# Re-placement of the split-weight slots, the cross-attention K weight units and the K/Q projection buffers in SBUF

A Trainium2 kernel in raw Bass, reviewed for correctness before it was run.

## The reference

~~~python
import math
import jax, jax.numpy as jnp
from jax import lax
import numpy as np
D_MODEL = 1024
BATCH = 1
SEQ = 512
DEPTH = 2
N_MEM = 256
D_MIX = D_MODEL
D_DIFF = D_MIX // 2
N_DIFF_HEADS = 4
DIFF_V_DIM = D_DIFF // N_DIFF_HEADS
DIFF_QK_DIM = DIFF_V_DIM // 2
ROPE_DIM = DIFF_QK_DIM // 4
ROPE_THETA = 500000.0
D_GMLP = D_MIX - D_DIFF
N_GMLP_GROUPS = 4
GMLP_GROUP_DIM = D_GMLP // N_GMLP_GROUPS
CHUNK = 128
Q_BLOCK = 128
N_CROSS_HEADS = 4
CROSS_HEAD_DIM = D_MODEL // N_CROSS_HEADS
D_FF = ((8 * D_MODEL // 3 + 255) // 256) * 256
D_IN = 3 * D_DIFF + 2 * D_GMLP
NORM_EPS = 1e-6
NEG_INF = -1e30
kernel_name = 'hybrid_diffattn_gmlp_macaron'
def rms_norm(x, g):
    xf = x.astype(jnp.float32)
    y = xf * lax.rsqrt(jnp.mean(xf * xf, axis=-1, keepdims=True) + NORM_EPS)
    return (y * g.astype(jnp.float32)).astype(x.dtype)
def layer_norm(x, g, b):
    xf = x.astype(jnp.float32)
    mu = jnp.mean(xf, axis=-1, keepdims=True)
    xc = xf - mu
    y = xc * lax.rsqrt(jnp.mean(xc * xc, axis=-1, keepdims=True) + NORM_EPS)
    return (y * g.astype(jnp.float32) + b.astype(jnp.float32)).astype(x.dtype)
def swiglu(x, wgu, wd):
    gate, up = jnp.split(x @ wgu, 2, axis=-1)
    return (jax.nn.silu(gate) * up) @ wd
def rope_tables(positions):
    inv_freq = 1.0 / (ROPE_THETA ** (jnp.arange(0, ROPE_DIM, 2, dtype=jnp.float32) / ROPE_DIM))
    ang = positions.astype(jnp.float32)[..., None] * inv_freq
    return jnp.cos(ang), jnp.sin(ang)
def partial_rope(t, cos, sin):
    c = cos[:, :, None, None, :].astype(t.dtype)
    s = sin[:, :, None, None, :].astype(t.dtype)
    half = ROPE_DIM // 2
    t1 = t[..., :half]
    t2 = t[..., half:ROPE_DIM]
    return jnp.concatenate([t1 * c - t2 * s, t2 * c + t1 * s, t[..., ROPE_DIM:]], axis=-1)
def diff_attention(q, k, v, lam):
    b, s = q.shape[0], q.shape[1]
    nb = s // Q_BLOCK
    k1 = k[..., 0, :].transpose(0, 2, 1, 3)
    k2 = k[..., 1, :].transpose(0, 2, 1, 3)
    vh = v.transpose(0, 2, 1, 3)
    qb = (q * (DIFF_QK_DIM ** -0.5)).reshape(b, nb, Q_BLOCK, N_DIFF_HEADS, 2, DIFF_QK_DIM)
    qb = qb.transpose(1, 0, 3, 4, 2, 5)
    key_pos = jnp.arange(s)
    lam32 = lam.astype(jnp.float32)
    def one_block(args):
        qblk, start = args
        q_pos = start + jnp.arange(Q_BLOCK)
        causal = key_pos[None, :] <= q_pos[:, None]
        s1 = jnp.einsum('bhqd,bhkd->bhqk', qblk[:, :, 0], k1).astype(jnp.float32)
        s2 = jnp.einsum('bhqd,bhkd->bhqk', qblk[:, :, 1], k2).astype(jnp.float32)
        p1 = jax.nn.softmax(jnp.where(causal, s1, NEG_INF), axis=-1)
        p2 = jax.nn.softmax(jnp.where(causal, s2, NEG_INF), axis=-1)
        w = (p1 - lam32 * p2).astype(vh.dtype)
        return jnp.einsum('bhqk,bhkd->bhqd', w, vh)
    out = lax.map(one_block, (qb, jnp.arange(nb) * Q_BLOCK))
    return out.transpose(1, 0, 3, 2, 4).reshape(b, s, N_DIFF_HEADS, DIFF_V_DIM)
def chunked_spatial_gating(u, v, ws, bs, ln_g, ln_b):
    b, s = u.shape[0], u.shape[1]
    vn = layer_norm(v, ln_g, ln_b)
    vc = vn.reshape(b, s // CHUNK, CHUNK, N_GMLP_GROUPS, GMLP_GROUP_DIM)
    causal = jnp.tril(jnp.ones((CHUNK, CHUNK), dtype=bool))
    w = jnp.where(causal[None], ws, 0)
    mixed = jnp.einsum('gts,bnsgc->bntgc', w, vc) + bs.T[None, None, :, :, None]
    return (u * mixed.reshape(b, s, N_GMLP_GROUPS, GMLP_GROUP_DIM)).reshape(b, s, D_GMLP)
def cross_attention(hn, mem_n, wq, wkv, wo):
    b, s = hn.shape[0], hn.shape[1]
    m = mem_n.shape[1]
    q = (hn @ wq).reshape(b, s, N_CROSS_HEADS, CROSS_HEAD_DIM)
    kv = (mem_n @ wkv).reshape(b, m, 2, N_CROSS_HEADS, CROSS_HEAD_DIM)
    sc = jnp.einsum('bshd,bmhd->bhsm', q, kv[:, :, 0]).astype(jnp.float32) * (CROSS_HEAD_DIM ** -0.5)
    p = jax.nn.softmax(sc, axis=-1).astype(hn.dtype)
    o = jnp.einsum('bhsm,bmhd->bshd', p, kv[:, :, 1]).reshape(b, s, D_MODEL)
    return o @ wo
def setup_inputs(seed: int = 0) -> dict:
    key = jax.random.key(seed)
    ks = jax.random.split(key, 32)
    f32 = jnp.float32
    def nrm(k, shape, fan_in):
        return jax.random.normal(k, shape, f32) * (fan_in ** -0.5)
    def gain(k, shape):
        return 1.0 + 0.02 * jax.random.normal(k, shape, f32)
    L = DEPTH
    return {
        'x': jax.random.normal(ks[0], (BATCH, SEQ, D_MODEL), f32),
        'mem': jax.random.normal(ks[1], (BATCH, N_MEM, D_MODEL), f32),
        'positions': jnp.broadcast_to(jnp.arange(SEQ, dtype=jnp.int32)[None, :], (BATCH, SEQ)),
        'ffn1_norm': gain(ks[2], (L, D_MODEL)),
        'ffn1_wgu': nrm(ks[3], (L, D_MODEL, 2 * D_FF), D_MODEL),
        'ffn1_wd': nrm(ks[4], (L, D_FF, D_MODEL), D_FF),
        'mix_norm': gain(ks[5], (L, D_MODEL)),
        'w_in': nrm(ks[6], (L, D_MODEL, D_IN), D_MODEL),
        'lam_q1': 0.1 * jax.random.normal(ks[7], (L, DIFF_QK_DIM), f32),
        'lam_k1': 0.1 * jax.random.normal(ks[8], (L, DIFF_QK_DIM), f32),
        'lam_q2': 0.1 * jax.random.normal(ks[9], (L, DIFF_QK_DIM), f32),
        'lam_k2': 0.1 * jax.random.normal(ks[10], (L, DIFF_QK_DIM), f32),
        'subln': gain(ks[11], (L, DIFF_V_DIM)),
        'gmlp_ln_g': gain(ks[12], (L, N_GMLP_GROUPS, GMLP_GROUP_DIM)),
        'gmlp_ln_b': 0.02 * jax.random.normal(ks[13], (L, N_GMLP_GROUPS, GMLP_GROUP_DIM), f32),
        'gmlp_ws': nrm(ks[14], (L, N_GMLP_GROUPS, CHUNK, CHUNK), CHUNK),
        'gmlp_bs': gain(ks[15], (L, N_GMLP_GROUPS, CHUNK)),
        'w_out': nrm(ks[16], (L, D_MIX, D_MODEL), D_MIX),
        'cross_norm': gain(ks[17], (L, D_MODEL)),
        'mem_norm': gain(ks[18], (L, D_MODEL)),
        'cross_wq': nrm(ks[19], (L, D_MODEL, D_MODEL), D_MODEL),
        'cross_wkv': nrm(ks[20], (L, D_MODEL, 2 * D_MODEL), D_MODEL),
        'cross_wo': nrm(ks[21], (L, D_MODEL, D_MODEL), D_MODEL),
        'ffn2_norm': gain(ks[22], (L, D_MODEL)),
        'ffn2_wgu': nrm(ks[23], (L, D_MODEL, 2 * D_FF), D_MODEL),
        'ffn2_wd': nrm(ks[24], (L, D_FF, D_MODEL), D_FF),
        'final_norm': gain(ks[25], (D_MODEL,)),
    }
def reference(x, mem, positions, ffn1_norm, ffn1_wgu, ffn1_wd, mix_norm, w_in,
              lam_q1, lam_k1, lam_q2, lam_k2, subln, gmlp_ln_g, gmlp_ln_b, gmlp_ws,
              gmlp_bs, w_out, cross_norm, mem_norm, cross_wq, cross_wkv, cross_wo,
              ffn2_norm, ffn2_wgu, ffn2_wd, final_norm):
    b, s = x.shape[0], x.shape[1]
    cos, sin = rope_tables(positions)
    h = x
    for i in range(DEPTH):
        h = h + 0.5 * swiglu(rms_norm(h, ffn1_norm[i]), ffn1_wgu[i], ffn1_wd[i])
        hn = rms_norm(h, mix_norm[i])
        proj = hn @ w_in[i]
        q, k, v, gu, gv = jnp.split(
            proj, [D_DIFF, 2 * D_DIFF, 3 * D_DIFF, 3 * D_DIFF + D_GMLP], axis=-1)
        q = partial_rope(q.reshape(b, s, N_DIFF_HEADS, 2, DIFF_QK_DIM), cos, sin)
        k = partial_rope(k.reshape(b, s, N_DIFF_HEADS, 2, DIFF_QK_DIM), cos, sin)
        v = v.reshape(b, s, N_DIFF_HEADS, DIFF_V_DIM)
        lam_init = 0.8 - 0.6 * math.exp(-0.3 * i)
        lam = (jnp.exp(jnp.sum(lam_q1[i].astype(jnp.float32) * lam_k1[i].astype(jnp.float32)))
               - jnp.exp(jnp.sum(lam_q2[i].astype(jnp.float32) * lam_k2[i].astype(jnp.float32)))
               + lam_init)
        attn = diff_attention(q, k, v, lam)
        attn = (rms_norm(attn, subln[i]) * (1.0 - lam_init)).reshape(b, s, D_DIFF)
        gu = jax.nn.gelu(gu, approximate=False).reshape(b, s, N_GMLP_GROUPS, GMLP_GROUP_DIM)
        gv = jax.nn.gelu(gv, approximate=False).reshape(b, s, N_GMLP_GROUPS, GMLP_GROUP_DIM)
        gm = chunked_spatial_gating(gu, gv, gmlp_ws[i], gmlp_bs[i], gmlp_ln_g[i], gmlp_ln_b[i])
        h = h + jnp.concatenate([attn, gm], axis=-1) @ w_out[i]
        h = h + cross_attention(rms_norm(h, cross_norm[i]), rms_norm(mem, mem_norm[i]),
                                cross_wq[i], cross_wkv[i], cross_wo[i])
        h = h + 0.5 * swiglu(rms_norm(h, ffn2_norm[i]), ffn2_wgu[i], ffn2_wd[i])
    return rms_norm(h, final_norm)
_drawn_inputs = setup_inputs
def setup_inputs(seed=0):
    import zlib
    import numpy as np
    out = dict(_drawn_inputs(seed))
    spreads = {}
    factors = {'ffn1_norm': 4.313,
     'lam_q2': 5.189,
     'subln': 4.606,
     'gmlp_ln_g': 8.0,
     'gmlp_ln_b': 8.0,
     'gmlp_bs': 5.954,
     'cross_norm': 8.0,
     'mem_norm': 8.0,
     'ffn2_norm': 6.488,
     'final_norm': 2.816}
    for name, (base, spread) in spreads.items():
        noise = np.random.default_rng([zlib.crc32(name.encode()), seed]).standard_normal(out[name].shape)
        drawn = base * np.exp(spread * noise) if base else spread * noise
        out[name] = __import__('jax').numpy.asarray(drawn.astype(out[name].dtype))
    for name, factor in factors.items():
        out[name] = (out[name] * factor).astype(out[name].dtype)
    return out
~~~

## The kernel before

This version passed the check below.

Parts that the change does not touch are left out, as marked.

~~~python
import math
from contextlib import ExitStack
import numpy as np
import concourse.bass as bass
from concourse import mybir
P = 128
D = 1024
S = 512
M = 256
LAYERS = 2
FF = 2816
KT = D // P
ST = S // P
MT = M // P
HT = FF // P
HK = HT // 2
HEADS = 4
HALF = 8
EPS = 1e-6
QK_SCALE = 64.0 ** -0.5
CROSS_SCALE = 256.0 ** -0.5
NEG = -1e30
UP1 = 0
GV = UP1 + 20
QQ = GV + 2
KK = QQ + 2
GU = KK + 2
VV = GU + 2
CK = VV + 2
CV = CK + 4
WO = CV + 4
WQ = WO + 4
CO = WQ + 4
UP2 = CO + 4
UNITS = UP2 + 20
assert UNITS % 2 == 0
STAGES = 4
BULK = 168 * 128
G_FFN1, G_FINAL, G_MIX, G_CROSS, G_FFN2, G_MEM, G_SUBLN = 0, 16, 24, 40, 56, 72, 88
HS = S // 2
FAST = 18
WHOLE = HT - FAST
CHUNKS = 8
FFN_UNITS = 20
# ... lines 45 to 57 left out
FFN_ORDER = ffn_order()
FFN_AT = {name: n for n, name in enumerate(name for name in FFN_ORDER if name[0] != "S")}
# ... lines 60 to 74 left out
def macaron_kernel(nc, x, mem, positions, ffn1_norm, ffn1_wgu, ffn1_wd, mix_norm, w_in,
# ... lines 76 to 81 left out
    ALU = mybir.AluOpType
    ACT = mybir.ActivationFunctionType
    AX = mybir.AxisListType
    ds = bass.ds
    ctx = ExitStack()
    with ctx:
        def sem(name):
            return ctx.enter_context(nc.semaphore(name))
        top = [16512]
        def sb(name, shape, dt=f32, at=None):
            size = 4 * int(np.prod(shape[1:]))
            size += -size % 32
            if at is None:
                at = top[0]
                top[0] += size
            return nc.alloc_sbuf_tensor_at(name, shape, dt, offset=at)
        ident = sb("ident", [P, P])
# ... lines 99 to 128 left out
        ang = sb("ang", [P, 3, ST, HALF])
        assert top[0] <= BULK, top[0]
        top[0] = BULK
        h = sb("h", [P, KT, S])
        hn_at = top[0]
        hn_hi = sb("hn_hi", [P, KT, S], f32r)
        hn_lo = sb("hn_lo", [P, KT, S], f32r)
        aux_at = top[0]
        mem_in = sb("mem_in", [P, MT, D])
        raw = sb("raw", [P, 2, 2048])
        w_hi_at = top[0]
        w_hi = sb("w_hi", [P, 2, 2048], f32r)
        top[0] += 256
        w_lo_at = top[0]
        w_lo = sb("w_lo", [P, 2, 2048], f32r)
        top[0] += 256
        rb = sb("rb", [P, S])
        sumsq_at = top[0]
        sumsq = sb("sumsq", [P, S])
        tmp = sb("tmp", [P, 3, S])
        sh = top[0]
        K1 = 1024
        form_hi = sb("form_hi", [P, 2048], f32r, w_hi_at + 64)
        form_lo = sb("form_lo", [P, 2048], f32r, w_lo_at + 192)
        sraw = [sb("sraw0", [P, 2048], f32, w_hi_at + 8 * K1 + 256), sb("sraw1", [P, 2048], f32, w_lo_at + 8 * K1 + 256)]
        sums = sb("sums", [P, 4, S], f32, sumsq_at)
        G = sb("G", [P, 2, S], f32, aux_at)
        U = sb("U", [P, 2, S], f32, aux_at + 4 * K1)
        tb = sb("tb", [P, 2, 2, S], f32, aux_at)
        t_hi = sb("t_hi", [P, 4, 4, HS], f32r, sh)
        t_lo = sb("t_lo", [P, 4, 4, HS], f32r, sh + 16 * K1)
        t_raw = sb("t_raw", [P, 4, 4, HS], f32, sh + 16 * K1)
        wn_hi = sb("wn_hi", [P, 1536], f32r, sh + 32 * K1)
        wn_lo = sb("wn_lo", [P, 1536], f32r, sh + 38 * K1)
        hid_hi = sb("hid_hi", [P, 5, S], f32r, sh + 44 * K1)
        hid_lo = sb("hid_lo", [P, 5, S], f32r, sh + 54 * K1)
        n3_hi = sb("n3_hi", [P, 2048], f32r, sh + 64 * K1)
        n3_lo = sb("n3_lo", [P, 2048], f32r, sh + 72 * K1)
        Gn = sb("Gn", [P, S], f32, sh + 83 * K1)
        more_hi = sb("more_hi", [P, 2, 1536], f32r, sh + 64 * K1 + 64)
        more_lo = sb("more_lo", [P, 2, 1536], f32r, sh + 76 * K1 + 192)
        assert sh + 88 * K1 + 192 <= 229344, sh + 88 * K1
        gu = sb("gu", [P, HEADS, S], f32, sh)
        wsT_hi = sb("wsT_hi", [P, HEADS, P], f32r, sh + 8 * K1)
        wsT_lo = sb("wsT_lo", [P, HEADS, P], f32r, sh + 10 * K1)
        ln_g = sb("ln_g", [P, HEADS * P], f32, sh + 12 * K1)
        ln_b = sb("ln_b", [P, HEADS * P], f32, sh + 14 * K1)
        bs_b = sb("bs_b", [P, HEADS * P], f32, sumsq_at)
        bst = sb("bst", [P, ST, HEADS, 6], f32, sh + 32 * K1)
        k_tok = sb("k_tok", [P, ST, S], f32, sh + 24 * K1)
        odd = sh + 64
        far = sh + 256
        wsr = sb("wsr", [P, HEADS, P], f32, far + 64 * K1)
        mg_hi = sb("mg_hi", [P, KT, M], f32r, odd + 16 * K1)
        mg_lo = sb("mg_lo", [P, KT, M], f32r, odd + 24 * K1 + 128)
        kc_hi = sb("kc_hi", [P, KT, M], f32r, odd)
        kc_lo = sb("kc_lo", [P, KT, M], f32r, odd + 8 * K1)
        vc_at = [(aux_at, aux_at + 4 * K1), (aux_at + 2 * K1, aux_at + 6 * K1),
                 (far + 64 * K1, far + 72 * K1), (far + 66 * K1, far + 74 * K1)]
        vc_hi = [sb(f"vc_hi{n}", [P, MT, 256], f32r, a) for n, (a, _) in enumerate(vc_at)]
        vc_lo = [sb(f"vc_lo{n}", [P, MT, 256], f32r, a) for n, (_, a) in enumerate(vc_at)]
        qT_hi = sb("qT_hi", [P, HEADS, S], f32r, far + 32 * K1)
        qT_lo = sb("qT_lo", [P, HEADS, S], f32r, far + 40 * K1)
        gm_hi = sb("gm_hi", [P, HEADS, S], f32r, far + 48 * K1)
        gm_lo = sb("gm_lo", [P, HEADS, S], f32r, far + 56 * K1)
        kT_hi = sb("kT_hi", [P, HEADS, S], f32r, far + 64 * K1)
        kT_lo = sb("kT_lo", [P, HEADS, S], f32r, far + 72 * K1)
        q_tok = sb("q_tok", [P, ST, S], f32, far + 80 * K1)
        ex = sb("ex", [P, 2, 2, S], f32, far + 80 * K1)
        v_hi = sb("v_hi", [P, ST, S], f32r, hn_at)
        v_lo = sb("v_lo", [P, ST, S], f32r, hn_at + 8 * K1)
        wT_hi = sb("wT_hi", [P, ST, S], f32r, hn_at + 16 * K1)
        wT_lo = sb("wT_lo", [P, ST, S], f32r, hn_at + 24 * K1)
        qc_hi = sb("qc_hi", [P, 2, 2, S], f32r, far + 16 * K1)
        qc_lo = sb("qc_lo", [P, 2, 2, S], f32r, far + 24 * K1)
        o_hi = sb("o_hi", [P, KT, S], f32r, far + 32 * K1)
        o_lo = sb("o_lo", [P, KT, S], f32r, far + 48 * K1)
        wc_hi = sb("wc_hi", [P, MT, S], f32r, far + 80 * K1)
        wc_lo = sb("wc_lo", [P, MT, S], f32r, far + 84 * K1)
        scaled = sb("scaled", [P, KT, S], f32, hn_at)
        x_in = sb("x_in", [P, ST, D], f32, sh)
        rows = sb("rows", [90, P], f32, sh + 28 * K1)
        lam_in = sb("lam_in", [P, 4, LAYERS * 64], f32, sh + 29 * K1)
        lam_pr = sb("lam_pr", [P, 2, LAYERS, 64], f32, sh + 31 * K1)
        pos_i = sb("pos_i", [ST, P], i32, sh + 33 * K1)
        pos_f = sb("pos_f", [ST, P], f32, sh + 34 * K1)
        o_sb = sb("o_sb", [P, ST, D], f32, sh + 16 * K1)
        FIN_BANK = (0, 2, 4, 6)
        STAT_BANK, STAT_COL = FIN_BANK[2] + 1, 3 * P
        ps = ctx.enter_context(nc.psum_tensor("ps", [P, 8, 512], f32))
# ... lines 219 to 232 left out
        x_squared = sem("x_squared")
        w_rounded = sem("w_rounded")
        w_split = sem("w_split")
        w_used = sem("w_used")
        x_turned = sem("x_turned")
# ... lines 238 to 353 left out
        CHAIN = ST * 4 + 2 * ST + ST + 16 * 3 + HEADS * 2 + 1 + 2 * HEADS
# ... lines 355 to 388 left out
        def piece(w, spare, c, p):
            tiles = len(chunk_tiles(c))
            if (c, p) == (0, 3):
                return spare[:, 4, :].rearrange("p (t c) -> p t c", c=256)
            a = quarter_at(p, tiles)
            return w[:, a:a + tiles * 256].rearrange("p (t c) -> p t c", c=256)
        def raw_quarter(u, p, tiles):
            b = (p % 2) * 256
            return raw[:, u % 2, 0:tiles * 512].rearrange("p (t c) -> p t c", c=512)[:, :, b:b + 256]
        def unit_half(w, half):
            return w[:, 0, :].rearrange("p (g c) -> p g c", g=2)[:, :, half * 512:(half + 1) * 512]
        def unit_quarter(w, n):
            return w[:, 0, :].rearrange("p (g c) -> p g c", g=2)[:, :, n * 256:(n + 1) * 256]
        def n3_half(w, half):
            return w.rearrange("p (g c) -> p g c", g=2)[:, :, half * 512:(half + 1) * 512]
        block = ctx.enter_context(nc.Block())
        @block.sync
        def _(sp):
            def load(L, u, i, per, parts):
                assert len(parts) == 2
                sp.wait_ge(w_split, unit_no(L, u, i, per) + 1)
                for (a, k, c, src) in parts:
                    dst = raw[:, u % 2, a:a + k * c].rearrange("p (k c) -> p k c", c=c)
                    sp.dma_start(dst, src.rearrange("o (k p) c -> (o p) k c", p=P))\
                      .then_inc(w_loaded[u % 2], 16)
            def first_load():
                for n in range(4):
                    for g in range(2):
                        c = g * 1024 + n * 256
                        dst = raw[:, 0, c:c + 256].rearrange("p (k c) -> p k c", c=P)
                        src = ffn1_wgu[0, n * 256:(n + 1) * 256, g * FF:g * FF + P]
                        sp.dma_start(dst, src.rearrange("(k p) c -> p k c", p=P)).then_inc(first_loaded[n], 16)
            def load_down(L, u, tiles, half, wd):
                sp.wait_ge(w_split, unit_no(L, u) + 1)
                n = len(tiles)
                dst = raw[:, u % 2, 0:n * 512].rearrange("p (t c) -> p t c", c=512)
                for a, b in ((0, n - 1), (n - 1, n)):
                    src = wd[L, (tiles[0] + a) * P:(tiles[0] + b) * P, half * 512:(half + 1) * 512]
                    sp.dma_start(dst[:, a:b, :], src.rearrange("(t p) c -> p t c", p=P)).then_inc(w_loaded[u % 2], 16)
            def ffn_loads(L, up, wgu, wd):
                F = 2 * L + (up == UP2)
# ... lines 430 to 461 left out
            for L in range(0, LAYERS):
# ... lines 463 to 467 left out
                token_loads(L, VV, w_in, 1024)
                feature_loads(L, CK, cross_wkv, 0, 8)
                feature_loads(L, WO, w_out, 0, 4)
                feature_loads(L, WQ, cross_wq, 0, 4)
# ... lines 472 to 543 left out
        def _(act):
# ... lines 545 to 553 left out
            act.dma_start(pos_i[:, :], positions[0].rearrange("(t p) -> t p", p=P)).then_inc(pos_loaded, 16)
            for n, v in enumerate([lam_q1, lam_k1, lam_q2, lam_k2]):
                act.dma_start(lam_in[:, n, :], v.rearrange("l d -> (l d)").unsqueeze(0).to_broadcast([P, LAYERS * 64]))\
                   .then_inc(lam_loaded, 16)
            def round_unit(L, u, i=0, per=2):
                n = unit_no(L, u, i, per)
                s = u % 2
                act.wait_ge(w_loaded[s], 32 * (L * (UNITS // 2) + u // 2 + (per // 2) * i + 1))
                act.wait_ge(w_used, n + 1)
                act.activation(w_hi[:, s, :], raw[:, s, :], ACT.Copy).then_inc(w_rounded, 1)
            def round_tile(no, m, gcol):
                act.wait_ge(h_ready, no)
                act.activation(hn_hi[:, slice(m, m + 1), :], h[:, slice(m, m + 1), :], ACT.Copy,
                               scale=gains[:, slice(gcol, gcol + 1)]).then_inc(hn_rounded, 1)
            def square_tile(m, b, sum_before):
                if sum_before > 0:
                    act.wait_ge(sum_ready, sum_before)
                act.activation(tmp[:, b:b + 1, :], h[:, slice(m, m + 1), :], ACT.Square).then_inc(sq_ready, 1)
            def copy_rb(n, bank):
# ... lines 573 to 579 left out
                act.activation(mask_r[down, 0, :], rb[down, P:2 * P], ACT.Copy)
                act.activation(mask_r[up, 1, :], rb[up, 2 * P:3 * P], ACT.Copy)
                act.activation(mask_r[down, 1, :], rb[down, 0:P], ACT.Copy)
                act.activation(pick_r[up, 0, up], ident[up, up], ACT.Copy)
                act.activation(pick_r[down, 0, up], ident[down, down], ACT.Copy)
                act.activation(pick_r[up, 1, down], ident[up, up], ACT.Copy)
                act.activation(pick_r[down, 1, down], ident[down, down], ACT.Copy).then_inc(setup_act, 1)
            def first_unit(n):
                act.wait_ge(first_loaded[n], 32)
                act.activation(unit_quarter(w_hi, n), unit_quarter(raw, n), ACT.Copy)\
                   .then_inc((half_rounded, half_rounded, half_rounded, w_rounded)[n], 1)
            def square_input(t):
                act.wait_ge(x_loaded[t], 16)
                if t:
                    act.wait_ge(x_squared, t)
                act.activation(tmp[:, 0:2, :], x_in[:, t, :].rearrange("p (a c) -> p a c", c=S), ACT.Square,
                               accum_out=xsq[:, t:t + 1]).then_inc(x_squared, 1)
            def copy_input(n):
                t, c = divmod(n, 2)
# ... lines 599 to 630 left out
            def ffn(L, f, up, stage, rb_no, gain, next_gain, next_unit):
                F = 2 * L + f
# ... lines 633 to 641 left out
                    for b in range(2):
                        last = act.activation(tb[:, k % 2, b, :], h[:, k + 4 * b, :], ACT.Copy,
                                              scale=gains[:, gain + k + 4 * b:gain + k + 4 * b + 1])
                    last.then_inc(t_scaled, 1)
                def pair_rounded(k):
                    act.wait_ge(t_made, F * 12 + 3 * k + 3)
                    act.activation(t_hi[:, k, :, :], t_raw[:, k, :, :], ACT.Copy).then_inc(t_rounded, 1)
                def slot_round(kind, i, slot, size):
                    u = wait_raw(kind, i)
                    act.activation(w_hi[:, slot, 0:size], raw[:, u % 2, 0:size], ACT.Copy).then_inc(w_rounded, 1)
                def whole_silu(i):
                    act.wait_ge(n_gated, whole_no(F, i))
                    act.activation(Gn[:, :], Gn[:, :], ACT.Silu).then_inc(n_silu, 1)
                def whole_hid(i):
                    act.wait_ge(n_read, whole_no(F, i))
                    act.activation(hid_hi[:, hid_slot(i), :], Gn[:, :], ACT.Copy).then_inc(hid_rounded, 1)
                def fast_silu_(q):
                    act.wait_ge(x_read, fast_no(F, q))
                    act.activation(G[:, q % 2, :], G[:, q % 2, :], ACT.Silu).then_inc(fast_silu, 1)
# ... lines 661 to 704 left out
                def third_round(half):
                    u = wait_raw("N", 3)
                    act.activation(n3_half(n3_hi, half), n3_half(raw[:, u % 2, :], half), ACT.Copy).then_inc(wn_rounded, 1)
                def down_round(c, p):
                    u = wait_raw("DA" if p < 2 else "DB", c)
# ... lines 710 to 801 left out
                act.wait_ge(second_product, step_no(F, FAST - 2, 3))
                act.activation(more_hi[:, 0, :], raw[:, u % 2, 0:1536], ACT.Copy).then_inc(w_rounded, FFN_UNITS - 3)
                fast_silu_(FAST - 1)
                down_round(CHUNKS - 1, 1)
                fast_hid(FAST - 1)
                def round_next(n):
                    u = next_unit + n
                    act.wait_ge(w_loaded[n], 32 * (L * (UNITS // 2) + u // 2 + 1))
                    if n:
                        act.wait_ge(s_split, fast_no(F, FAST - 1))
                    else:
                        act.wait_ge(first_product, step_no(F, FAST - 1, 3))
                    act.activation(w_hi[:, n, :], raw[:, n, :], ACT.Copy).then_inc(w_rounded, 1)
                act.wait_ge(second_forms, fast_no(F, FAST - 1))
                for m in range(KT):
                    if m == 2 and not final:
                        round_next(0)
                    if m == 4 and not final and f == 0:
                        round_next(1)
                    no = tile_no(L, stage, m)
                    if final:
                        act.wait_ge(h_ready, no)
# ... lines 824 to 828 left out
            for L in range(0, LAYERS):
# ... lines 830 to 910 left out
                round_mg(0)
                round_unit(L, CK)
                round_gm(2)
                round_mg(1)
                act.activation(sm[:, 0, 0:1], ident[:, 0:1], ACT.Exp)
                for t in range(ST):
# ... lines 917 to 920 left out
                    act.activation(v_hi[:, t, :], ps[:, t, :], ACT.Copy, scale=rtok[:, t:t + 1])\
                       .then_inc(v_rounded, 1)
                round_unit(L, CK + 1)
                def kv_bank(n):
                    return 1 if n == 1 else 2
# ... lines 926 to 934 left out
                def exponentials(s):
                    qb, b = s % 4, s % 2
                    N = (qb + 1) * P
# ... lines 938 to 945 left out
                def kv_high(s):
                    n = s // 2
                    act.wait_ge(w_used, used(L, CK + n))
                    act.activation(kc_hi[:, 2 * n:2 * n + 2, :] if n < 4 else vc_hi[n - 4][:, :, :],
                                   ps[:, kv_bank(n), :].rearrange("p (k c) -> p k c", c=M), ACT.Copy)\
                       .then_inc(kv_rounded, 1)
                for s in range(22):
# ... lines 953 to 960 left out
                    if s % 2 and s < 16:
                        round_unit(L, CK + s // 2 + 2)
                    if s >= 5:
                        hd, part = divmod(s - 5, 4)
# ... lines 965 to 987 left out
                def round_qc(hd):
                    b = hd % 2
                    act.wait_ge(w_used, used(L, WQ + hd))
                    act.activation(qc_hi[:, b, :, :], ps[:, 4 + 2 * b:6 + 2 * b, :], ACT.Copy).then_inc(qc_rounded, 1)
                def cross_exp(hd):
                    act.wait_ge(cnb_ready, L * 4 + hd + 1)
# ... lines 994 to 1027 left out
                for c in range(2):
                    act.activation(o_sb[:, t, c * 512:(c + 1) * 512], ps[:, FIN_BANK[t] + c, :],
                                   ACT.Copy, scale=rtok[:, t:t + 1]).then_inc(fin_ready, 1)
        @block.vector
        def _(dve):
            def split_unit(L, u, i=0, per=2):
                s = u % 2
                dve.wait_ge(w_rounded, unit_no(L, u, i, per) + 1)
                z = 2048
                dve.tensor_tensor(out=w_lo[:, s, 0:z], in0=raw[:, s, 0:z], in1=w_hi[:, s, 0:z].bitcast(f32),
                                  op=ALU.subtract).then_inc(w_split, 1)
            def split_half(L, u, half):
                s = u % 2
                if half == 0:
                    dve.wait_ge(w_rounded, unit_no(L, u) + 1)
                z = 1024
                c = slice(half * z, (half + 1) * z)
                last = dve.tensor_tensor(out=w_lo[:, s, c], in0=raw[:, s, c], in1=w_hi[:, s, c].bitcast(f32),
                                         op=ALU.subtract)
                if half == 1:
                    last.then_inc(w_split, 1)
            def add_tile(products, m, bank, factor):
                dve.wait_ge(w_used, products)
                dve.scalar_tensor_tensor(out=h[:, slice(m, m + 1), :], in0=ps[:, bank:bank + 1, :], scalar=factor,
                                         in1=h[:, slice(m, m + 1), :], op0=ALU.mult, op1=ALU.add).then_inc(h_ready, 1)
            def low_tile(no, m, gcol):
                dve.wait_ge(hn_rounded, no)
                dve.scalar_tensor_tensor(out=hn_lo[:, slice(m, m + 1), :], in0=h[:, slice(m, m + 1), :],
                                         scalar=gains[:, slice(gcol, gcol + 1)],
                                         in1=hn_hi[:, slice(m, m + 1), :].bitcast(f32),
                                         op0=ALU.mult, op1=ALU.subtract).then_inc(hn_ready, 1)
            def mean_square(n, bank, col=0):
# ... lines 1060 to 1067 left out
            setup(dve.memset(pick_r[:, :, :].bitcast(f32), 0.0))
            dve.memset(msh[:, :], 0.0).then_inc(w_split, 2)
            dve.memset(rh[:, :], 0.0).then_inc(w_used, 2)
            dve.memset(ratio[:, :], 0.0).then_inc(w_loaded[0], 32)
# ... lines 1072 to 1081 left out
                                ps[:, n % 6, :].rearrange("p (k c) -> p k c", c=P)).then_inc(h_ready, 1)
            done[0] += 1
            low_tile(1, 0, 0)
            low_tile(2, 1, 1)
            dve.wait_ge(pos_loaded, 16)
            setup(dve.tensor_copy(pos_f[:, :], pos_i[:, :]))
            low_tile(3, 2, 2)
            low_tile(4, 3, 3)
            dve.wait_ge(half_rounded, 2)
            dve.tensor_tensor(out=unit_half(w_lo, 0), in0=unit_half(raw, 0), in1=unit_half(w_hi, 0).bitcast(f32),
                              op=ALU.subtract).then_inc(half_split, 1)
            dve.wait_ge(setup_pe, 2)
            setup(dve.tensor_copy(gains[:, LAYERS * KT:], ps[:, 6, LAYERS * KT:90]))
            low_tile(5, 4, 4)
            low_tile(6, 5, 5)
            dve.wait_ge(w_rounded, 1)
            dve.tensor_tensor(out=unit_half(w_lo, 1), in0=unit_half(raw, 1), in1=unit_half(w_hi, 1).bitcast(f32),
                              op=ALU.subtract).then_inc(w_split, 1)
            low_tile(7, 6, 6)
            low_tile(8, 7, 7)
            dve.wait_ge(x_squared, ST)
            dve.tensor_scalar(msq[:, :], xsq[:, :], 1.0 / D, EPS, ALU.mult, ALU.add).then_inc(ms_ready, 1)
            dve.wait_ge(setup_pe, 3)
            setup(dve.tensor_copy(pos_t[:, :], ps[:, 7, LAYERS * KT:LAYERS * KT + ST]))
            dve.wait_ge(lam_loaded, 16 * 4)
            for n in range(2):
# ... lines 1108 to 1140 left out
            def ffn(L, f, up, stage, stat_no, next_gain, next_unit):
                F = 2 * L + f
# ... lines 1143 to 1153 left out
                    dve.wait_ge(t_made, no + 2)
                    dve.tensor_tensor(out=t[3], in0=t[1], in1=b[2], op=ALU.add).then_inc(t_made, 1)
                def pair_low(k):
                    dve.wait_ge(t_rounded, F * 4 + k + 1)
                    dve.tensor_tensor(out=t_lo[:, k, :, :], in0=t_raw[:, k, :, :], in1=t_hi[:, k, :, :].bitcast(f32),
                                      op=ALU.subtract).then_inc(t_ready, 1)
                def slot_low(n, kind, i, slot, size):
                    u = up + FFN_AT[kind, i]
                    dve.wait_ge(w_rounded, base + n)
                    dve.tensor_tensor(out=w_lo[:, slot, 0:size], in0=raw[:, u % 2, 0:size],
                                      in1=w_hi[:, slot, 0:size].bitcast(f32), op=ALU.subtract).then_inc(w_split, 1)
                def banks(i):
                    return 2 * min(i, 3)
                def whole_gate(i):
                    if i < 3:
                        dve.wait_ge(w_used, base + i + 3)
                    else:
                        dve.wait_ge(n_done, F + 1)
                    if i:
                        dve.wait_ge(hid_ready, hid_no(F, i - 1))
# ... lines 1174 to 1250 left out
                def third_split(half):
                    u = up + FFN_AT["N", 3]
                    dve.wait_ge(wn_rounded, wn_rounded_no(F, 1 + half))
                    dve.tensor_tensor(out=n3_half(n3_lo, half), in0=n3_half(raw[:, u % 2, :], half),
                                      in1=n3_half(n3_hi, half).bitcast(f32), op=ALU.subtract)\
                       .then_inc((wn_ready, w_split)[half], 1)
                def down_split(c, p):
                    u = up + FFN_AT["DA" if p < 2 else "DB", c]
                    dve.wait_ge(wn_rounded, wn_rounded_no(F, 3 + 4 * c + p))
                    dve.tensor_tensor(out=piece(wn_lo, hid_lo, c, p), in0=raw_quarter(u, p, len(chunk_tiles(c))),
                                      in1=piece(wn_hi, hid_hi, c, p).bitcast(f32), op=ALU.subtract)\
                       .then_inc((wn_ready, w_split)[p % 2], 2 if (c, p) == (CHUNKS - 1, 1) else 1)
                def add_part(c, m):
                    dve.wait_ge(d_done, d_no(F, c, m))
# ... lines 1265 to 1440 left out
                down_split(CHUNKS - 1, 0)
                dve.wait_ge(w_rounded, base + FFN_UNITS)
                u = up + FFN_UNITS - 1
                dve.tensor_tensor(out=more_lo[:, 0, :], in0=raw[:, u % 2, 0:1536], in1=more_hi[:, 0, :].bitcast(f32),
# ... lines 1445 to 1482 left out
            for L in range(0, LAYERS):
# ... lines 1484 to 1617 left out
                def maxima(s):
                    qb, b = s % 4, s % 2
                    N = (qb + 1) * P
# ... lines 1621 to 1631 left out
                def attn_weights(s):
                    hd, qb, b = s // 4, s % 4, s % 2
                    N = (qb + 1) * P
# ... lines 1635 to 1649 left out
                for s in range(22):
# ... lines 1651 to 1663 left out
                    if 1 <= s <= 17:
                        split_half(L, CK + s // 2 + 1, s % 2)
                    if s % 2 and s < 16:
                        kv_low(s)
                    if s < 16:
                        attn_weights(s)
                    if s == 0:
                        low_gm(3)
                        split_half(L, CK + 1, 0)
                    if s >= 5:
                        hd, part = divmod(s - 5, 4)
# ... lines 1675 to 1702 left out
                def low_qc(hd):
                    b = hd % 2
                    dve.wait_ge(qc_rounded, L * 4 + hd + 1)
                    dve.tensor_tensor(out=qc_lo[:, b, :, :], in0=ps[:, 4 + 2 * b:6 + 2 * b, :],
                                      in1=qc_hi[:, b, :, :].bitcast(f32), op=ALU.subtract).then_inc(qc_ready, 1)
                def cross_max(hd):
                    dve.wait_ge(csc_done, L * 4 + hd + 1)
# ... lines 1710 to 1754 left out
        @block.tensor
        def _(pe):
            def product(dst, a_hi, a_lo, b_hi, b_lo, start, stop):
                pe.matmul(dst, a_hi, b_hi, start=start, stop=False)
                pe.matmul(dst, a_hi, b_lo, start=False, stop=False)
                return pe.matmul(dst, a_lo, b_hi, start=False, stop=stop)
            def wait_unit(L, u, i=0, per=2):
                pe.wait_ge(w_split, unit_no(L, u, i, per) + 3)
            def wtile(u, a, n=P):
                return w_hi[:, u % 2, a:a + n], w_lo[:, u % 2, a:a + n]
            def token_sums(sum_no_, bank):
                pe.wait_ge(sum_ready, sum_no_)
                for t in range(ST):
                    last = pe.matmul(ps[:, bank, t:t + 1], sumsq[:, t * P:(t + 1) * P], ones[:, 0:1],
                                     start=True, stop=True)
                last.then_inc(stat_done, 1)
            def broadcast(values, bank, done_sem):
                for t in range(ST):
                    last = pe.transpose(ps[:, bank, t * P:(t + 1) * P], values[:, t:t + 1].to_broadcast([P, P]),
# ... lines 1774 to 1801 left out
            def ffn(L, f, up, stage):
                F = 2 * L + f
# ... lines 1804 to 1806 left out
                def wait_split(kind, i):
                    pe.wait_ge(w_split, base + FFN_AT[kind, i] + 3)
                def whole_unit(i, hook=None, waits=False):
                    in_halves = start_of_all and i == 0
                    if in_halves:
                        for k in range(4):
                            if k % 2 == 0:
                                pe.wait_ge(half_rounded, k // 2 + 1)
                            pe.wait_ge(hn_ready, hn_no(L, stage, k))
                            for g in range(2):
                                a = g * 1024 + k * P
                                pe.matmul(ps[:, g, :], w_hi[:, 0, a:a + P], hn_hi[:, k, :], start=k == 0, stop=False)
                                pe.matmul(ps[:, g, :], w_hi[:, 0, a:a + P], hn_lo[:, k, :], start=False, stop=False)
                        pe.wait_ge(half_split, 1)
                        for k in range(4):
                            for g in range(2):
                                a = g * 1024 + k * P
                                pe.matmul(ps[:, g, :], w_lo[:, 0, a:a + P], hn_hi[:, k, :], start=False, stop=False)
                        pe.wait_ge(setup_dve, HALF + 3)
                        pe.transpose(ps[:, 7, LAYERS * KT:LAYERS * KT + ST], pos_f[:, :], ident[0:ST, 0:ST])\
                          .then_inc(setup_pe, 1)
                    else:
                        wait_split("N", i)
                    for k in range(4 if in_halves else 0, KT):
                        if waits:
                            pe.wait_ge(hn_ready, hn_no(L, stage, k))
                        if hook and k in hook:
                            hook[k]()
                        if in_halves and k == 4:
                            wait_split("N", i)
                        for g in range(2):
                            a = g * 1024 + k * P
                            last = product(ps[:, 2 * i + g, :], w_hi[:, i % 2, a:a + P], w_lo[:, i % 2, a:a + P],
                                           hn_hi[:, k, :], hn_lo[:, k, :], k == 0, k == KT - 1)
                    last.then_inc(w_used, 1)
                def send_rb():
                    pe.wait_ge(r_ready, L * 4 + (1 if f == 0 else 4))
                    broadcast(rtok, 6 if start_of_all else 7, rb_done)
                def third_unit():
                    pe.wait_ge(wn_ready, wn_no(F, 1))
                    pe.wait_ge(rb_ready, L * 3 + (1 if f == 0 else 3))
                    pe.wait_ge(n_read, whole_no(F, 0))
                    for k in range(KT):
                        if k == 4:
                            wait_split("N", 3)
                        for g in range(2):
                            a = g * 1024 + k * P
                            last = product(ps[:, 6 + g, :], n3_hi[:, a:a + P], n3_lo[:, a:a + P],
                                           hn_hi[:, k, :], hn_lo[:, k, :], k == 0, k == KT - 1)
                    last.then_inc(n_done, 1)
                def down_tile(bank, t, weights, first, stop):
                    b = hid_slot(t)
                    return product(ps[:, bank, :], weights[0], weights[1], hid_hi[:, b, :], hid_lo[:, b, :], first, stop)
                def first_chunk():
                    pe.wait_ge(hid_ready, hid_no(F, 1))
# ... lines 1862 to 1946 left out
                def fast_part(dst, a, form, src, start):
                    for k in range(4):
                        a_hi, a_lo = (w[:, a + k * P:a + (k + 1) * P] for w in form)
                        b_hi, b_lo = src(k)
                        pe.matmul(dst, a_hi, b_hi, start=start and k == 0, stop=False, skip_group_check=not start)
                        pe.matmul(dst, a_hi, b_lo, start=False, stop=False, skip_group_check=not start)
                        last = pe.matmul(dst, a_lo, b_hi, start=False, stop=k == 3, skip_group_check=not start)
                    return last
                def fast_step(q, *parts):
                    b = q % 2
                    X, W, Y = ps[:, pair(q), 0:HS], ps[:, pair(q) + 1, 0:HS], ps[:, pair(q) + 1, HS:S]
# ... lines 1958 to 1973 left out
                    if 2 in parts:
                        pe.wait_ge(first_forms, 2 * fast_no(F, q))
                        pe.wait_ge(g0_read, fast_no(F, q))
                        if q == 0:
                            pe.wait_ge(t_ready, F * 4 + 4)
                        fast_part(X, 1536, form, mixed(1), False).then_inc(first_product, 1)
                    if 3 in parts:
                        fast_part(W, 1024, form, mixed(2), True).then_inc(first_product, 1)
                    if 4 in parts:
                        pe.wait_ge(second_forms, fast_no(F, q))
                        pe.wait_ge(b_copied, fast_no(F, q))
                        fast_part(X, 512, more, mixed(0), False).then_inc(second_product, 1)
                    if 5 in parts:
                        pe.wait_ge(c_copied, fast_no(F, q))
                        fast_part(X, 0, more, block(1, 1), False).then_inc(second_product, 1)
                    if 6 in parts:
                        pe.wait_ge(s_split, fast_no(F, q))
                        pe.wait_ge(u1_read, fast_no(F, q))
                        fast_part(W, 1024, more, mixed(3), False).then_inc(second_product, 1)
                def sum_tokens():
                    token_sums((L * STAGES + stage) * 9, 6)
# ... lines 1995 to 2051 left out
            for L in range(0, LAYERS):
# ... lines 2053 to 2059 left out
                for s in range(2):
                    token_unit(L, QQ + s, s, 4, ST, hn_hi, hn_lo, wait=after_ms)
                for s in range(2):
                    token_unit(L, KK + s, s, 0, ST, hn_hi, hn_lo,
# ... lines 2064 to 2156 left out
                def cross_kv(s):
                    n, c = s // 2, s % 2
                    if c == 0:
                        wait_unit(L, CK + n)
                        if n >= 2:
                            pe.wait_ge(kv_ready, L * 8 + (1 if n == 2 else n))
# ... lines 2163 to 2175 left out
                for s in range(19):
                    late = s % 4 == 1 and s > 1
                    if s < 16:
                        hd, qb, b = s // 4, s % 4, s % 2
                        N = (qb + 1) * P
# ... lines 2181 to 2329 left out
_INS = ['x', 'mem', 'positions', 'ffn1_norm', 'ffn1_wgu', 'ffn1_wd', 'mix_norm', 'w_in', 'lam_q1', 'lam_k1',
        'lam_q2', 'lam_k2', 'subln', 'gmlp_ln_g', 'gmlp_ln_b', 'gmlp_ws', 'gmlp_bs', 'w_out', 'cross_norm',
        'mem_norm', 'cross_wq', 'cross_wkv', 'cross_wo', 'ffn2_norm', 'ffn2_wgu', 'ffn2_wd', 'final_norm']
def kernel(**inputs):
# ... lines 2334 to 2339 left out
    for name in _INS:
        a = _np.ascontiguousarray(inputs[name])
        arrays[f"in_{name}_dram"] = a
        args.append(nc.dram_tensor(f"in_{name}_dram", a.shape, _mybir.dt.from_np(a.dtype), kind="ExternalInput").ap())
    args.append(nc.dram_tensor("out_dram", (1, S, D), _mybir.dt.float32, kind="ExternalOutput").ap())
# ... lines 2345 to 2348 left out
~~~

## The change

The two slots of the rounded and residual weights become separate tensors 8448 bytes apart, so that a second pair, `wk_hi` and `wk_lo`, can sit in the same space at offsets of 64 and 192 bytes. The four cross-attention K units use that pair, and `unit_hi` and `unit_lo` choose by unit number. `kc_hi` and `kc_lo` move to the plain base `sh`, and `qc_hi` and `qc_lo` move onto the offset addresses of `mg_hi` and `mg_lo`. The stationary operands of the K projection and of the cross scores then start at the same kind of offset as the other stationary buffers, with the arithmetic and the semaphores unchanged.

~~~diff
--- before.py
+++ after.py
@@ -136,19 +136,21 @@
         aux_at = top[0]
         mem_in = sb("mem_in", [P, MT, D])
         raw = sb("raw", [P, 2, 2048])
         w_hi_at = top[0]
-        w_hi = sb("w_hi", [P, 2, 2048], f32r)
-        top[0] += 256
+        w_hi = [sb(f"w_hi{n}", [P, 2048], f32r, w_hi_at + n * 8448) for n in range(2)]
+        top[0] += 2 * 8192 + 256
         w_lo_at = top[0]
-        w_lo = sb("w_lo", [P, 2, 2048], f32r)
-        top[0] += 256
+        w_lo = [sb(f"w_lo{n}", [P, 2048], f32r, w_lo_at + n * 8448) for n in range(2)]
+        top[0] += 2 * 8192 + 256
         rb = sb("rb", [P, S])
         sumsq_at = top[0]
         sumsq = sb("sumsq", [P, S])
         tmp = sb("tmp", [P, 3, S])
         sh = top[0]
         K1 = 1024
+        wk_hi = [sb(f"wk_hi{n}", [P, 2048], f32r, w_hi_at + 64 + n * 8192) for n in range(2)]
+        wk_lo = [sb(f"wk_lo{n}", [P, 2048], f32r, w_lo_at + 192 + n * 8192) for n in range(2)]
         form_hi = sb("form_hi", [P, 2048], f32r, w_hi_at + 64)
         form_lo = sb("form_lo", [P, 2048], f32r, w_lo_at + 192)
         sraw = [sb("sraw0", [P, 2048], f32, w_hi_at + 8 * K1 + 256), sb("sraw1", [P, 2048], f32, w_lo_at + 8 * K1 + 256)]
         sums = sb("sums", [P, 4, S], f32, sumsq_at)
@@ -180,10 +182,10 @@
         far = sh + 256
         wsr = sb("wsr", [P, HEADS, P], f32, far + 64 * K1)
         mg_hi = sb("mg_hi", [P, KT, M], f32r, odd + 16 * K1)
         mg_lo = sb("mg_lo", [P, KT, M], f32r, odd + 24 * K1 + 128)
-        kc_hi = sb("kc_hi", [P, KT, M], f32r, odd)
-        kc_lo = sb("kc_lo", [P, KT, M], f32r, odd + 8 * K1)
+        kc_hi = sb("kc_hi", [P, KT, M], f32r, sh)
+        kc_lo = sb("kc_lo", [P, KT, M], f32r, sh + 8 * K1)
         vc_at = [(aux_at, aux_at + 4 * K1), (aux_at + 2 * K1, aux_at + 6 * K1),
                  (far + 64 * K1, far + 72 * K1), (far + 66 * K1, far + 74 * K1)]
         vc_hi = [sb(f"vc_hi{n}", [P, MT, 256], f32r, a) for n, (a, _) in enumerate(vc_at)]
         vc_lo = [sb(f"vc_lo{n}", [P, MT, 256], f32r, a) for n, (_, a) in enumerate(vc_at)]
@@ -198,10 +200,10 @@
         v_hi = sb("v_hi", [P, ST, S], f32r, hn_at)
         v_lo = sb("v_lo", [P, ST, S], f32r, hn_at + 8 * K1)
         wT_hi = sb("wT_hi", [P, ST, S], f32r, hn_at + 16 * K1)
         wT_lo = sb("wT_lo", [P, ST, S], f32r, hn_at + 24 * K1)
-        qc_hi = sb("qc_hi", [P, 2, 2, S], f32r, far + 16 * K1)
-        qc_lo = sb("qc_lo", [P, 2, 2, S], f32r, far + 24 * K1)
+        qc_hi = sb("qc_hi", [P, 2, 2, S], f32r, odd + 16 * K1)
+        qc_lo = sb("qc_lo", [P, 2, 2, S], f32r, odd + 24 * K1 + 128)
         o_hi = sb("o_hi", [P, KT, S], f32r, far + 32 * K1)
         o_lo = sb("o_lo", [P, KT, S], f32r, far + 48 * K1)
         wc_hi = sb("wc_hi", [P, MT, S], f32r, far + 80 * K1)
         wc_lo = sb("wc_lo", [P, MT, S], f32r, far + 84 * K1)
@@ -394,12 +396,16 @@
             return w[:, a:a + tiles * 256].rearrange("p (t c) -> p t c", c=256)
         def raw_quarter(u, p, tiles):
             b = (p % 2) * 256
             return raw[:, u % 2, 0:tiles * 512].rearrange("p (t c) -> p t c", c=512)[:, :, b:b + 256]
+        def unit_hi(u):
+            return (wk_hi if CK <= u < CK + 4 else w_hi)[u % 2]
+        def unit_lo(u):
+            return (wk_lo if CK <= u < CK + 4 else w_lo)[u % 2]
         def unit_half(w, half):
-            return w[:, 0, :].rearrange("p (g c) -> p g c", g=2)[:, :, half * 512:(half + 1) * 512]
+            return w.rearrange("p (g c) -> p g c", g=2)[:, :, half * 512:(half + 1) * 512]
         def unit_quarter(w, n):
-            return w[:, 0, :].rearrange("p (g c) -> p g c", g=2)[:, :, n * 256:(n + 1) * 256]
+            return w.rearrange("p (g c) -> p g c", g=2)[:, :, n * 256:(n + 1) * 256]
         def n3_half(w, half):
             return w.rearrange("p (g c) -> p g c", g=2)[:, :, half * 512:(half + 1) * 512]
         block = ctx.enter_context(nc.Block())
         @block.sync
@@ -559,9 +565,9 @@
                 n = unit_no(L, u, i, per)
                 s = u % 2
                 act.wait_ge(w_loaded[s], 32 * (L * (UNITS // 2) + u // 2 + (per // 2) * i + 1))
                 act.wait_ge(w_used, n + 1)
-                act.activation(w_hi[:, s, :], raw[:, s, :], ACT.Copy).then_inc(w_rounded, 1)
+                act.activation(unit_hi(u)[:, :], raw[:, s, :], ACT.Copy).then_inc(w_rounded, 1)
             def round_tile(no, m, gcol):
                 act.wait_ge(h_ready, no)
                 act.activation(hn_hi[:, slice(m, m + 1), :], h[:, slice(m, m + 1), :], ACT.Copy,
                                scale=gains[:, slice(gcol, gcol + 1)]).then_inc(hn_rounded, 1)
@@ -585,9 +591,9 @@
                 act.activation(pick_r[up, 1, down], ident[up, up], ACT.Copy)
                 act.activation(pick_r[down, 1, down], ident[down, down], ACT.Copy).then_inc(setup_act, 1)
             def first_unit(n):
                 act.wait_ge(first_loaded[n], 32)
-                act.activation(unit_quarter(w_hi, n), unit_quarter(raw, n), ACT.Copy)\
+                act.activation(unit_quarter(w_hi[0], n), unit_quarter(raw[:, 0, :], n), ACT.Copy)\
                    .then_inc((half_rounded, half_rounded, half_rounded, w_rounded)[n], 1)
             def square_input(t):
                 act.wait_ge(x_loaded[t], 16)
                 if t:
@@ -647,9 +653,9 @@
                     act.wait_ge(t_made, F * 12 + 3 * k + 3)
                     act.activation(t_hi[:, k, :, :], t_raw[:, k, :, :], ACT.Copy).then_inc(t_rounded, 1)
                 def slot_round(kind, i, slot, size):
                     u = wait_raw(kind, i)
-                    act.activation(w_hi[:, slot, 0:size], raw[:, u % 2, 0:size], ACT.Copy).then_inc(w_rounded, 1)
+                    act.activation(w_hi[slot][:, 0:size], raw[:, u % 2, 0:size], ACT.Copy).then_inc(w_rounded, 1)
                 def whole_silu(i):
                     act.wait_ge(n_gated, whole_no(F, i))
                     act.activation(Gn[:, :], Gn[:, :], ACT.Silu).then_inc(n_silu, 1)
                 def whole_hid(i):
@@ -810,9 +816,9 @@
                     if n:
                         act.wait_ge(s_split, fast_no(F, FAST - 1))
                     else:
                         act.wait_ge(first_product, step_no(F, FAST - 1, 3))
-                    act.activation(w_hi[:, n, :], raw[:, n, :], ACT.Copy).then_inc(w_rounded, 1)
+                    act.activation(w_hi[n][:, :], raw[:, n, :], ACT.Copy).then_inc(w_rounded, 1)
                 act.wait_ge(second_forms, fast_no(F, FAST - 1))
                 for m in range(KT):
                     if m == 2 and not final:
                         round_next(0)
@@ -1033,17 +1039,17 @@
             def split_unit(L, u, i=0, per=2):
                 s = u % 2
                 dve.wait_ge(w_rounded, unit_no(L, u, i, per) + 1)
                 z = 2048
-                dve.tensor_tensor(out=w_lo[:, s, 0:z], in0=raw[:, s, 0:z], in1=w_hi[:, s, 0:z].bitcast(f32),
+                dve.tensor_tensor(out=unit_lo(u)[:, 0:z], in0=raw[:, s, 0:z], in1=unit_hi(u)[:, 0:z].bitcast(f32),
                                   op=ALU.subtract).then_inc(w_split, 1)
             def split_half(L, u, half):
                 s = u % 2
                 if half == 0:
                     dve.wait_ge(w_rounded, unit_no(L, u) + 1)
                 z = 1024
                 c = slice(half * z, (half + 1) * z)
-                last = dve.tensor_tensor(out=w_lo[:, s, c], in0=raw[:, s, c], in1=w_hi[:, s, c].bitcast(f32),
+                last = dve.tensor_tensor(out=unit_lo(u)[:, c], in0=raw[:, s, c], in1=unit_hi(u)[:, c].bitcast(f32),
                                          op=ALU.subtract)
                 if half == 1:
                     last.then_inc(w_split, 1)
             def add_tile(products, m, bank, factor):
@@ -1087,16 +1093,16 @@
             setup(dve.tensor_copy(pos_f[:, :], pos_i[:, :]))
             low_tile(3, 2, 2)
             low_tile(4, 3, 3)
             dve.wait_ge(half_rounded, 2)
-            dve.tensor_tensor(out=unit_half(w_lo, 0), in0=unit_half(raw, 0), in1=unit_half(w_hi, 0).bitcast(f32),
+            dve.tensor_tensor(out=unit_half(w_lo[0], 0), in0=unit_half(raw[:, 0, :], 0), in1=unit_half(w_hi[0], 0).bitcast(f32),
                               op=ALU.subtract).then_inc(half_split, 1)
             dve.wait_ge(setup_pe, 2)
             setup(dve.tensor_copy(gains[:, LAYERS * KT:], ps[:, 6, LAYERS * KT:90]))
             low_tile(5, 4, 4)
             low_tile(6, 5, 5)
             dve.wait_ge(w_rounded, 1)
-            dve.tensor_tensor(out=unit_half(w_lo, 1), in0=unit_half(raw, 1), in1=unit_half(w_hi, 1).bitcast(f32),
+            dve.tensor_tensor(out=unit_half(w_lo[0], 1), in0=unit_half(raw[:, 0, :], 1), in1=unit_half(w_hi[0], 1).bitcast(f32),
                               op=ALU.subtract).then_inc(w_split, 1)
             low_tile(7, 6, 6)
             low_tile(8, 7, 7)
             dve.wait_ge(x_squared, ST)
@@ -1159,10 +1165,10 @@
                                       op=ALU.subtract).then_inc(t_ready, 1)
                 def slot_low(n, kind, i, slot, size):
                     u = up + FFN_AT[kind, i]
                     dve.wait_ge(w_rounded, base + n)
-                    dve.tensor_tensor(out=w_lo[:, slot, 0:size], in0=raw[:, u % 2, 0:size],
-                                      in1=w_hi[:, slot, 0:size].bitcast(f32), op=ALU.subtract).then_inc(w_split, 1)
+                    dve.tensor_tensor(out=w_lo[slot][:, 0:size], in0=raw[:, u % 2, 0:size],
+                                      in1=w_hi[slot][:, 0:size].bitcast(f32), op=ALU.subtract).then_inc(w_split, 1)
                 def banks(i):
                     return 2 * min(i, 3)
                 def whole_gate(i):
                     if i < 3:
@@ -1760,9 +1766,9 @@
                 return pe.matmul(dst, a_lo, b_hi, start=False, stop=stop)
             def wait_unit(L, u, i=0, per=2):
                 pe.wait_ge(w_split, unit_no(L, u, i, per) + 3)
             def wtile(u, a, n=P):
-                return w_hi[:, u % 2, a:a + n], w_lo[:, u % 2, a:a + n]
+                return unit_hi(u)[:, a:a + n], unit_lo(u)[:, a:a + n]
             def token_sums(sum_no_, bank):
                 pe.wait_ge(sum_ready, sum_no_)
                 for t in range(ST):
                     last = pe.matmul(ps[:, bank, t:t + 1], sumsq[:, t * P:(t + 1) * P], ones[:, 0:1],
@@ -1814,15 +1820,15 @@
                                 pe.wait_ge(half_rounded, k // 2 + 1)
                             pe.wait_ge(hn_ready, hn_no(L, stage, k))
                             for g in range(2):
                                 a = g * 1024 + k * P
-                                pe.matmul(ps[:, g, :], w_hi[:, 0, a:a + P], hn_hi[:, k, :], start=k == 0, stop=False)
-                                pe.matmul(ps[:, g, :], w_hi[:, 0, a:a + P], hn_lo[:, k, :], start=False, stop=False)
+                                pe.matmul(ps[:, g, :], w_hi[0][:, a:a + P], hn_hi[:, k, :], start=k == 0, stop=False)
+                                pe.matmul(ps[:, g, :], w_hi[0][:, a:a + P], hn_lo[:, k, :], start=False, stop=False)
                         pe.wait_ge(half_split, 1)
                         for k in range(4):
                             for g in range(2):
                                 a = g * 1024 + k * P
-                                pe.matmul(ps[:, g, :], w_lo[:, 0, a:a + P], hn_hi[:, k, :], start=False, stop=False)
+                                pe.matmul(ps[:, g, :], w_lo[0][:, a:a + P], hn_hi[:, k, :], start=False, stop=False)
                         pe.wait_ge(setup_dve, HALF + 3)
                         pe.transpose(ps[:, 7, LAYERS * KT:LAYERS * KT + ST], pos_f[:, :], ident[0:ST, 0:ST])\
                           .then_inc(setup_pe, 1)
                     else:
@@ -1835,9 +1841,9 @@
                         if in_halves and k == 4:
                             wait_split("N", i)
                         for g in range(2):
                             a = g * 1024 + k * P
-                            last = product(ps[:, 2 * i + g, :], w_hi[:, i % 2, a:a + P], w_lo[:, i % 2, a:a + P],
+                            last = product(ps[:, 2 * i + g, :], w_hi[i % 2][:, a:a + P], w_lo[i % 2][:, a:a + P],
                                            hn_hi[:, k, :], hn_lo[:, k, :], k == 0, k == KT - 1)
                     last.then_inc(w_used, 1)
                 def send_rb():
                     pe.wait_ge(r_ready, L * 4 + (1 if f == 0 else 4))
~~~

## The check

The check is the build for the chip, then a run in the instruction-level simulator with its race detector on. The run must end, and the outputs must be finite and agree with the reference within bounds. The ways it can end:

A. it passes
B. a data race: two accesses to the same memory (SBUF, PSUM or DRAM) that nothing orders, a PSUM bank conflict among them
C. a semaphore race: a wait that different increments can meet, or an increment or clear that is not ordered with a wait and can change what the wait sees
D. deadlock or hang: instructions wait on each other for ever, whether the build finds the cycle, the simulator stops, or the run times out
E. NaN or inf turns up in an output or on the way
F. wrong values: finite, but they differ from the reference by more than the check allows
G. a read of memory that was never written or still holds another tile's data, or an access out of bounds
H. the build refuses the kernel: no space, an operand or instruction that the hardware rules do not allow, or a check of the builder such as low-precision accumulation
I. the chip stops the program with an error

## The review, before the run

The change moves addresses only. No wait, increment or loop bound changes, so the risks are new overlaps and an access that still uses the old form.

**Total space.** `w_hi` and its pad took 16384 + 256 bytes. The new `top[0] += 2 * 8192 + 256` is the same 16640, so `w_lo_at`, `rb`, `sumsq_at` and `sh` do not move and the capacity assert is unaffected.

**Weight slots, relative to `w_hi_at`.**
- `w_hi[0]` is [0, 8192) and `w_hi[1]` is [8448, 16640).
- `wk_hi[0]` is [64, 8256) and `wk_hi[1]` is [8256, 16448).
- Slot 0 of either kind ends by 8256, and slot 1 of either kind starts at or after 8256.

**The same, relative to `w_lo_at`.** `wk_lo[0]` is [192, 8384), `wk_lo[1]` is [8384, 16576) and `w_lo[1]` is [8448, 16640). The parities are disjoint here too, and nothing reaches `rb` at 16640.

**Transitions.** CK = 30, CV = 34 and WO = 38.
- VV+1 (`w_hi[1]`) is beside CK (`wk_hi[0]`), and CK+3 (`wk_hi[1]`) is beside CV (`w_hi[0]`). Both pairs are disjoint.
- Same-parity reuse still has `act.wait_ge(w_used, n + 1)`. With the initial increment of 2, that means units through n-2 have been consumed.
- The residual write follows `w_rounded`, so it inherits that order.

**Overlap with FFN buffers.**
- `form_hi` is [64, 8256), now clear of `w_hi[1]`. The old slot 1 overlapped its last 64 bytes.
- `sraw0` and `w_hi[1]` now coincide, as do `sraw1` and `w_lo[1]`.
- The newly shared bytes are the last 256 of each `sraw`, or 64 columns. A reader that works in 128-column blocks already touched the old slot when reading that block. Old block j met `sraw` blocks j-1 and j, and new block j meets only j.
- `round_next(1)` keeps its `s_split` wait.

**`kc`, relative to `sh`.** `kc_hi` is [0, 8192) and `kc_lo` is [8192, 16384).
- Chunk n of `kc_hi` now covers exactly head n of `gu`. Before, it also hit the first 64 bytes of head n+1.
- The newly covered bytes [0, 64) belong to head 0, whose other bytes chunk 0 already covered.
- `kc_lo` chunks fall on `wsT_hi`, `wsT_lo`, `ln_g` and `ln_b` one for one, again a narrower overlap.
- `t_hi` is written in the FFN after cross attention.

**`qc`.** `qc_hi` is [16448, 24640) and `qc_lo` is [24768, 32960), exactly the ranges of `mg_hi` and `mg_lo`.
- `round_qc` waits for `used(L, WQ + hd)`. The WQ products come after every K and V unit in unit order, so the reads of `mg` are finished.
- `kc_lo` ends 64 bytes below, and `o_hi` and `qT_hi` start at 33024, above.
- The two `b` halves stay disjoint.

**Shapes, dtypes, alignment.** `unit_half` and `unit_quarter` now take 2-D `[P, 2048]` views, and every visible caller passes `w_hi[0]`, `w_lo[0]` or `raw[:, 0, :]`. `n3_half` already uses the same rearrange on a plain tensor. All offsets are multiples of 32, which meets the element-size start rule on the Trainium skill's SBUF page. Every new f32r tensor is written as f32r by the same ACT and DVE instructions. Values and PSUM use are unchanged.

**Least trusted place.** The left-out body of `cross_kv` must obtain its weights through `wtile(CK + n, ...)`. If it passed a bare `n`, parity would once have sufficed, but now the PE would read `w_hi` while ACT wrote `wk_hi`. A leftover three-index `w_hi[:, s, ...]` would fail on a list while the kernel is built. The visible `wait_unit(L, CK + n)` and `split_half(L, CK + s // 2 + 1, ...)` use true unit numbers. Every visible direct access is converted, including the `in_halves` path and `slot_low`.

Chances: A 0.84, B 0.06, C 0.01, D 0.01, E 0.01, F 0.03, G 0.01, H 0.03, I 0.00.

Forecast: A

## The result

The version passed the check. It also gave the right result on a Trainium2 chip.

## Why

The change moves buffers in SBUF and leaves every wait and increment as it was. It needs each new byte range to meet only accesses that the old waits already order, and every engine to take a unit from the same tensor. The check passed and the chip's result was right. What follows is the reading of the code that fits this.

**Unit slots.** Offsets here are from `w_hi_at`.
- `w_hi[0]` is [0, 8192), `w_hi[1]` is [8448, 16640), `wk_hi[0]` is [64, 8256) and `wk_hi[1]` is [8256, 16448).
- From `w_lo_at`, `wk_lo[0]` ends at 8384, where `wk_lo[1]` starts, and `w_lo[1]` starts at 8448.
- Slot 0 of either pair shares no byte with slot 1 of either pair. That matters because the rounding of one unit may run beside the products of the unit before it.
- For the same parity, `act.wait_ge(w_used, n + 1)`, with the initial `.then_inc(w_used, 2)`, leaves n-1 completed units. Units up to n-2 have therefore been consumed.
- This covers the changes of tensor at CK (unit 30) and at CV (unit 34). The residual follows through `w_rounded`.

**What a small slip would have cost (not run).**
- Had `w_hi[1]` stayed at 8192, `wk_hi[0]` would have covered its first 64 bytes. The same mistake on the residual side would have shared 192 bytes. Unit VV+1 and unit CK could then have been in flight on the same bytes, and `w_used` does not separate adjacent units.
- Had `wk_*` used the step of 8448 as well, `wk_hi[1]` would have ended at 16704, inside `w_lo[0]`. `wk_lo[1]` would have ended at 16832, inside `rb`.

**One choice for all engines.** `round_unit`, `split_unit`, `split_half` and `wtile` all take the tensor from `unit_hi(u)` or `unit_lo(u)`. If one of them had kept the plain `w_hi`, it would have read or written bytes 64 or 192 away from the others' for K units, by the parity of the unit. Since the body of `cross_kv` is left out, its use of the full unit number rests on the run that passed.

**`kc` on `sh`.**
- Chunk n of `kc_hi` is now [2048n, 2048n + 2048), exactly head n of `gu`. Before, chunks 0 to 2 also reached 64 bytes into head n+1, and chunk 3 reached 64 bytes into `wsT_hi`.
- `kc_lo` now starts at `sh` + 8192. Its chunks 0 to 3 fall on `wsT_hi`, `wsT_lo`, `ln_g` and `ln_b`.
- Two strips are reached earlier than before. Bytes [0, 64) are now in chunk 0 of `kc_hi`. Bytes [8192, 8256) are now in chunk 0 of `kc_lo`, where the old layout reached them with chunk 3 of `kc_hi`.
- The second strip is the first 16 columns of `wsT_hi` for head 0. The old chunk 0 of `kc_lo` already covered the other 112 columns of that head. A product that takes the head whole and had finished with those had finished with all of it; the code that reads `wsT_hi` is left out.

**`qc` on the `mg` addresses.** `qc_hi` is `sh` + [16448, 24640) and `qc_lo` is `sh` + [24768, 32960). `act.wait_ge(w_used, used(L, WQ + hd))` puts the write after the products of a WQ unit, which come after the K and V units that read `mg_hi` and `mg_lo`. `kc_lo` ends at 16384, 64 bytes below, and `o_hi` starts at 33024.

**Space and values.** `2 * 8192 + 256` equals the old 16640, so `sh` stays put. No arithmetic, dtype or PSUM bank changes.

**What is not settled.** The waits in the left-out parts of the `kv` and cross-score code were not read line by line. The race detector's pass stands in for them. Whether the new placement changes the speed is not shown.

## On a chip

A simulator pass with the race detector can leave open ordering that shows on silicon. Separately, the Trainium skill's VectorE page says that two consecutive Vector instructions with no wait between them can read stale data. The visible edits add no such pair, and the chip gave the right result, though nothing shown says how often it was run.

## The review in hindsight

The forecast of A was right. The deciding step was the table of byte ranges for both parities of `w_hi` and `wk_hi`, set beside the meaning of `act.wait_ge(w_used, n + 1)`. It showed that the two slots are disjoint in every pairing of the layouts and that reuse of a slot by equal parities is already ordered.

One step was thinner than it looks. For `kc_lo` the review says "again a narrower overlap". As a list of buffers that holds for every chunk. In bytes, however, chunk 0 gained `sh` + [8192, 8256), which the old layout reached only with chunk 3 of `kc_hi`, so that strip is now overwritten earlier. The argument the review used for bytes [0, 64), that the same chunk already covered the rest of that head, applies to this too, but it was not made there. The old `odd + 8 * K1` beside the new `sh + 8 * K1` shows the strip.

The least trusted place, the left-out body of `cross_kv`, turned out sound.

## What to carry to other kernels

When a change only moves buffers, write the old and new byte ranges side by side. For each byte that is newly covered, or covered earlier than before, find the wait that already orders it. With two alternating slots, check that every layout of one parity is disjoint from every layout of the other, because a wait that frees a slot two units later says nothing about the neighbour. Check also that one function chooses the tensor for the writer, the residual and the reader.
